# A change to a kernel

A Trainium2 kernel in Tile. Each change is traced through the code before it is run; then its result is given, and at the end why.

## The inputs

From the reference program:

~~~python
D_MODEL = 1024
BATCH = 1
SEQ = 512
DEPTH = 2
GRID_W = 64
CTX_LEN = 256
QBLOCK = 128
DIFF_HEADS = 4
DIFF_QK_DIM = 64
DIFF_V_DIM = 2 * DIFF_QK_DIM
DIFF_WIDTH = DIFF_HEADS * DIFF_V_DIM
S5_WIDTH = 512
S5_GROUP = 16
S5_GROUPS = S5_WIDTH // S5_GROUP
S5_STATE = 64
WIN_Q_HEADS = 8
WIN_KV_HEADS = 2
WIN_HEAD_DIM = 64
WIN_GROUP = WIN_Q_HEADS // WIN_KV_HEADS
WIN_WIDTH = WIN_Q_HEADS * WIN_HEAD_DIM
WINDOW = 128
ROPE_DIM = 64
N_BRANCHES = 3
D_FF = 4 * D_MODEL
ROPE_BASE = 10000.0
EPS = 1e-6
NEG_INF = -1e30
IN_WIDTHS = (2 * DIFF_HEADS * DIFF_QK_DIM, 2 * DIFF_HEADS * DIFF_QK_DIM, DIFF_WIDTH, S5_WIDTH,
             WIN_WIDTH, WIN_KV_HEADS * WIN_HEAD_DIM, WIN_KV_HEADS * WIN_HEAD_DIM, N_BRANCHES * D_MODEL)
D_IN = sum(IN_WIDTHS)
kernel_name = 'hybrid_diffattn_s5_swa_prefix_dit'
~~~

The reference program's inputs, by name, type and shape:

~~~text
x: float32 [1, 512, 1024]
c: float32 [1, 1024]
ctx: float32 [1, 256, 1024]
c_ctx: float32 [1024]
w_mod: float32 [2, 1024, 6144]
b_mod: float32 [2, 6144]
norm1_g: float32 [2, 1024]
norm2_g: float32 [2, 1024]
w_in: float32 [2, 1024, 5888]
diff_q_norm_g: float32 [2, 64]
diff_k_norm_g: float32 [2, 64]
diff_lam_q1: float32 [2, 64]
diff_lam_k1: float32 [2, 64]
diff_lam_q2: float32 [2, 64]
diff_lam_k2: float32 [2, 64]
diff_out_norm_g: float32 [2, 128]
s5_lambda_re: float32 [2, 2, 32, 64]
s5_lambda_im: float32 [2, 2, 32, 64]
s5_log_dt: float32 [2, 2, 32]
s5_b_re: float32 [2, 2, 32, 64, 16]
s5_b_im: float32 [2, 2, 32, 64, 16]
s5_c_re: float32 [2, 2, 32, 16, 64]
s5_c_im: float32 [2, 2, 32, 16, 64]
s5_d: float32 [2, 512]
s5_w_glu: float32 [2, 512, 512]
win_q_norm_g: float32 [2, 64]
win_k_norm_g: float32 [2, 64]
win_sink: float32 [2, 8]
w_proj_diff: float32 [2, 512, 1024]
w_proj_s5: float32 [2, 512, 1024]
w_proj_win: float32 [2, 512, 1024]
w_out: float32 [2, 1024, 1024]
w_ff1: float32 [2, 1024, 4096]
w_ff2: float32 [2, 4096, 1024]
~~~

## The kernel

This version passes the check below. Parts that the changes do not touch are left out, as marked.

~~~python
import math
from contextlib import ExitStack
import numpy as np
import concourse.bass as bass
import concourse.tile as tile
from concourse import mybir
FT = mybir.dt.float32
FR = mybir.dt.float32r
I32 = mybir.dt.int32
AF = mybir.ActivationFunctionType
OP = mybir.AluOpType
AX = mybir.AxisListType.X
PSUM = bass.MemoryType.PSUM
D = 1024
# ... lines 15 to 17 left out
T = NC_ + NL
# ... lines 19 to 25 left out
class Clk:
# ... lines 27 to 33 left out
        self.held = set()
# ... lines 35 to 57 left out
    def start(self, e, outs, ins, same=None):
        t = self.eng[e]
        same = same or e
# ... lines 61 to 108 left out
    def dma(self, e, o, i):
        t = self.start(e, [o], [i], "D")
# ... lines 111 to 114 left out
        for _, c in list(o.ap):
# ... lines 116 to 119 left out
        self.done("D", self.bw + 900.0, 0.0, [o], [i])
# ... lines 121 to 128 left out
    def fresh(self, tag, bufs, tile_ap):
        q = self.tags.setdefault(tag, [])
        if len(q) >= bufs:
# ... lines 132 to 134 left out
            for _, c in list(tile_ap.ap)[1:]:
# ... lines 136 to 142 left out
def _free(ap):
    n = 1
    for _, c in list(ap.ap)[1:]:
        n *= c
    return n
class Eng:
    def __init__(self, ck, e, real):
        self.ck, self.e, self.real = ck, e, real
    def __getattr__(self, name):
        f = getattr(self.real, name)
        def call(*args, **kw):
# ... lines 154 to 164 left out
            if self.e == "ACT":
                ptr = any(hasattr(kw.get(k), "ap") for k in ("scale", "bias"))
                c = (52.0 if any(a.space == PSUM for a in ins) else 93.0) + 0.833 * n + (93.0 if ptr else 0.0) + (93.0 if "accum_out" in kw else 0.0)
            elif self.e == "PO":
# ... lines 169 to 179 left out
class Prog:
# ... lines 181 to 188 left out
    def fire(self, name):
        self.events.add(name)
# ... lines 191 to 216 left out
def the_kernel(tc, A, out, dbg=None):
    nc = tc.nc
    P = Prog(tc, A, out, dbg)
    ck = P.ck
    V, S, PO, SY = (Eng(ck, e, r) for e, r in (("DVE", nc.vector), ("ACT", nc.scalar), ("PO", nc.gpsimd), ("SP", nc.sync)))
    fire = P.fire
    def rdy(*aps):
        return (ck.ready(*aps),)
    def rdp(*aps):
        return (ck.ready(*aps) + 300.0,)
    def idle(e, slack):
        return (ck.eng[e] - slack,)
    st = ExitStack()
    st.enter_context(tc.manual_schedule())
    cst = st.enter_context(tc.tile_pool(name="cst", bufs=1))
    cp_ = st.enter_context(tc.tile_pool(name="cp", bufs=30))
    wrp = st.enter_context(tc.tile_pool(name="wrp", bufs=10))
    wp = st.enter_context(tc.tile_pool(name="wp", bufs=2))
    gp_ = st.enter_context(tc.tile_pool(name="gp", bufs=6))
    xp_ = st.enter_context(tc.tile_pool(name="xp", bufs=6))
    op_ = st.enter_context(tc.tile_pool(name="op", bufs=3))
    mp_ = st.enter_context(tc.tile_pool(name="mp", bufs=2))
    sp = st.enter_context(tc.tile_pool(name="sp", bufs=8))
    ps = st.enter_context(tc.tile_pool(name="ps", bufs=2, space=PSUM))
    def new(pool, shape, dt, tag, name, bufs):
        t = pool.tile(shape, dt, tag=tag, name=name, bufs=bufs)
        ck.fresh(tag, bufs, t)
        return t
    def ct(name, dt=FT):
        return new(cp_, [128, 1024], dt, "C", name, 30)
    def gt_(n, name, dt=FT):
        return new(gp_, [128, 512], dt, "g", name, 6)[:, 0:n]
    def xt_(n, name, dt=FT):
        return new(xp_, [128, 776], dt, "x", name, 6)[:, 0:n]
    def ot_(n, name, dt=FT):
        return new(op_, [128, 512], dt, "o", name, 3)[:, 0:n]
    def small(n, name, dt=FT, th="g", bufs=4):
        return new(sp, [128, 8], dt, f"{th}_{name}", name, bufs)[:, 0:n]
    def pmm(name):
        return new(ps, [128, 512], FT, "mm", name, 2)
    def ptr(name):
        return new(ps, [128, 512], FT, "tr", name, 2)
    def psc(name):
        return new(ps, [128, 1024], FT, "sc", name, 2)
# ... lines 261 to 265 left out
        def matmul(o, lhsT, rhs, **kw):
            n = _free(rhs)
            if rhs.dtype == FR:
                c = max(103.0, 0.4233 * n)
            else:
                c = max(201.0, 1.676 * n) * (0.5 if 2 < o.ap[0][1] <= 64 else 1.0)
            r = nc.tensor.matmul(o, lhsT=lhsT, rhs=rhs, **kw)
            ck.op("PE", c, [o], [lhsT, rhs], 197.0, r)
            return r
        @staticmethod
        def transpose(o, i, idn):
            r = nc.tensor.transpose(o, i, idn)
            ck.op("PE", 109.0, [o], [i], 197.0, r)
            return r
    PE = TE
    def tt(e, o, a, b, op):
        return e.tensor_tensor(out=o, in0=a, in1=b, op=op)
    def stt(o, a, s, b, op0, op1):
        return V.scalar_tensor_tensor(o, a, s, b, op0=op0, op1=op1)
# ... lines 285 to 289 left out
    def act(o, a, f=AF.Copy, **kw):
        return S.activation(o, a, f, **kw)
    def put(dst, src):
        yield (rdy(src)[0] + 500.0,)
        SY.dma_start(dst, src)
    def slack(t0=[0.0]):
# ... lines 296 to 299 left out
    def rsqrt_steps(src, n, mul, w, out):
        x, a, b, y2, wi, y = [w[:, n * i:n * i + n] for i in range(6)]
        ts(x, src, mul, EPS, OP.mult, OP.add)
        yield rdy(x)
        wi, y = wi.bitcast(I32), y.bitcast(I32)
        V.tensor_scalar(wi, x.bitcast(I32), 1, None, op0=OP.arith_shift_right)
        yield rdy(wi)
        V.tensor_scalar(y, wi, -1.0, 1597463007.0, op0=OP.mult, op1=OP.add)
        y = y.bitcast(FT)
        for i in range(3):
            yield rdy(y)
            tt(V, a, y, y, OP.mult)
            yield rdy(a)
            stt(b, a, -0.5, x, OP.mult, OP.mult)
            yield rdy(b)
# ... lines 315 to 327 stand in the diff
    rope = cst.tile([128, 3, 4, 32], FT, name="rope")
    id16 = cst.tile([128, 16], FT, name="id16")
    sgn = cst.tile([128, 1], FT, name="sgn")
    ones = cst.tile([128, 1], FT, name="ones")
    gains = cst.tile([128, 4, 64], FT, name="gains")
    sink = cst.tile([128, 2, 8], FT, name="sink")
    nsink = cst.tile([128, 2, 8], FT, name="nsink")
    qss = cst.tile([128, 48], FT, name="qss")
# ... lines 336 to 347 left out
    def bcast_row(dst, src, n):
        SY.dma_start(dst, bass.AP(tensor=src.tensor, offset=src.offset, ap=[[0, 128], [1, n]]))
# ... lines 350 to 354 left out
    def vec_c(cst_):
        V.memset(sgn[0:64], 1.0)
        V.memset(sgn[64:128], -1.0)
        V.memset(ones, 1.0)
        pv = ptr("pvec2")
        PE.transpose(pv[:, 0:16], cst_[0:16], ident[0:16, 0:16])
        cw = cst.tile([128, 2, 16], FT, name="cw")
        act(cw[:, 0], pv[:, 0:16], AF.Tanh, scale=0.5)
        stt(cw[:, 1], cw[:, 0], 1.0, pv[:, 0:16], OP.add, OP.mult)
        ts(cv.rearrange("p k v -> p v k"), cw[:, 1].rearrange("p (v k) -> p v k", v=2), 0.5)
    def vec_l_loads():
# ... lines 366 to 372 left out
        PE.transpose(pv[:, 0:128], vst, ident)
        PE.transpose(pv[:, 128:130], vs2[0:2], ident[0:2, 0:2])
        V.tensor_copy(vecT, pv[:, 0:130])
    def vec_rest():
# ... lines 377 to 392 left out
        V.reduce_sum(lsum, lp[:, 0:256].rearrange("p (a d) -> p a d", d=64), axis=AX)
# ... lines 394 to 396 left out
        tt(V, neglam, lex[:, 2:4], lex[:, 0:2], OP.subtract)
# ... lines 398 to 410 left out
        def g(self, k, t0, n):
            if t0 >= NC_:
                return self.L[k // 2][:, k % 2, t0 - NC_:t0 - NC_ + n]
            return self.C[k // 4][:, k % 4, t0:t0 + n]
# ... lines 415 to 420 left out
        def g(self, k, t0, n):
            if t0 >= NC_:
                return self.L[k // 2][:, k % 2, t0 - NC_:t0 - NC_ + n]
            return self.C[:, k, t0:t0 + n]
# ... lines 425 to 446 left out
    def mod_start(ld, ahead):
        pm = [psc("pmod") for i in range(2)]
        ws = [next(ld) for i in range(ahead)]
        yield rdy(cv)
        for k in range(8):
            w = ws.pop(0)
            for i in range(2):
                yield rdy(w[i])
                for c in (0, 512):
                    PE.matmul(pm[i][0:2, c:c + 512], lhsT=cv[:, k], rhs=w[i][:, c:c + 512], start=k == 0, stop=k == 7)
# ... lines 457 to 462 left out
        yield rdy(pm[0])
        for c in (0, 512):
            for i in range(2):
                (act, V.tensor_copy)[i](row[i][0:2, c:c + 512], pm[i][0:2, c:c + 512])
        for c in (0, 4):
            for i in range(2):
                for m in range(c, c + 4):
                    PE.transpose(pt[:, 16 * i + 2 * m:16 * i + 2 * m + 2], row[i][0:2, 128 * m:128 * m + 128], ident[0:2, 0:2])
# ... lines 471 to 473 left out
        fire("mod00")
    def mod_thread(l, jobs, step):
        items = [(f0, vecs, k) for (f0, vecs) in jobs for k in range(8)]
        q = []
        def load(i):
            f0, vecs, k = items[i]
            w = new(mp_, [128, 256], FT, "mraw", "mraw", 3)
# ... lines 481 to 484 left out
        for i, (f0, vecs, k) in enumerate(items):
# ... lines 486 to 491 left out
            yield idle("PO", step)
            nv = 256 * len(vecs)
            if k == 0:
                acc = new(mp_, [128, 512], FT, "macc", "macc", 1)[:, 0:nv]
            t_ = acc if k == 0 else gt_(nv, "mtmp")
            for v in vecs:
                act(t_[:, 256 * v:256 * v + 256], w, scale=cv[:, k, v:v + 1])
            if k:
                tt(PO, acc, acc, t_, OP.add)
            if k == 7:
                yield (rdy(acc)[0] + 5000.0,)
                pm = ptr("pm")
                for i_ in range(nv // 128):
                    PE.transpose(pm[:, 128 * i_:128 * i_ + 128], acc[:, 128 * i_:128 * i_ + 128], ident)
                ms = small(4, "msum", bufs=1)[:, 0:nv // 128]
                V.reduce_sum(ms, pm[:, 0:nv].rearrange("p (a b) -> p a b", b=128), axis=AX)
# ... lines 508 to 511 left out
                if f0 == 1792:
                    fire(f"mod{l}a")
        fire(f"mod{l}")
    def norm_scale(l, which, vecs):
        p = 1 if which == 0 else 4
        for v in vecs:
            stt(nsc[:, l, which, :, v], mod[:, l, 8 * p:8 * p + 8, v], 1.0,
                ngain[:, l, which], OP.add, OP.mult)
    class Sq:
        def __init__(self, n):
            self.n, self.k, self.done = n, 0, 0
            P.cnt[2] += 1
            self.ev = f"sq{P.cnt[2]}"
            self.acc = gt_(n, "nacc")
        def add(self, x):
            P.spawn(1, self.adds(x))
        def adds(self, x):
            yield rdy(x)
            if self.k == 0:
                self.k = 1
                act(self.acc, x, AF.Square)
            else:
                sq = gt_(self.n, "nsq")
                act(sq, x, AF.Square)
                yield rdy(sq)
                tt(V, self.acc, self.acc, sq, OP.add)
            self.done += 1
            if self.done == 8:
                fire(self.ev)
    def norm(l, which, h, ahi, alo, t0, n, v, ev, sq):
        p = 0 if which == 0 else 3
        nt = n // 128
        yield sq.ev
# ... lines 545 to 556 stand in the diff
            stt(afs[k], h.g(k, t0, n), nsc[:, l, which, k, v:v + 1], rb[:, 0:n], OP.mult, OP.mult)
        first(0)
# ... lines 559 to 568 stand in the diff
        xn = Act("xn")
        for (t0, n, v, r, ev) in groups:
            rb = ptr("prb")
            for i in range(n // 128):
                PE.transpose(rb[:, 128 * i:128 * i + 128], r[:, i:i + 1].to_broadcast([128, 128]), ident)
            rbs = gt_(n, "nrb")
            act(rbs, rb[:, 0:n])
            for k in range(8):
                yield rdy(rbs)
                tt((V, PO)[k % 2], xn.g(k, t0, n), h.g(k, t0, n), rbs, OP.mult)
        yield "mod00"
        a = P.a1 = (Act("ah", FR), Act("al", FR))
        fire("a1")
        def first(k, t0, n, v):
            x = xn.g(k, t0, n)
            ts(x, x, nsc[:, 0, 0, k, v:v + 1], mod[:, 0, k, v:v + 1], OP.mult, OP.add)
            act(a[0].g(k, t0, n), x)
        for (t0, n, v, r, ev) in groups:
            first(0, t0, n, v)
            for k in range(8):
                yield 300.0
                if k < 7:
# ... lines 591 to 597 stand in the diff
    GEV = 1
    def plain(ap2, r0, k, c0, n):
        v = ap2[r0:r0 + 128 * k, c0:c0 + n].rearrange("(k p) n -> p k n", p=128)
        return (k, n, lambda a, hk: [(lambda rv: rv, v[:, a:a + hk])])
    def spec_wq(l, j):
        W = A["w_in"][l]
# ... lines 604 to 657 left out
    def w_issue():
# ... lines 659 to 663 left out
        raw = new(wrp, [128, 512], FT, "wraw", "wraw", 10)
        rv = raw.rearrange("p (k n) -> p k n", k=hk)
        for (dst, src) in srcs(qi * hk, hk):
            SY.dma_start(dst(rv), src)
# ... lines 668 to 671 left out
    class Wq:
        def __init__(self, k):
            self.hk, self.t = k // 4, []
        def __getitem__(self, ix):
            _, k, c = ix
            return self.t[k // self.hk][:, k % self.hk, c]
    subs = []
    def w_sub():
        while subs:
            a = subs.pop(0)
            tt(PO if ck.eng["PO"] + 600.0 < ck.eng["DVE"] else V, *a, OP.subtract)
    def w_split():
# ... lines 684 to 686 left out
        k, n, _ = specs[cur[2]]
        if cur[0] is None:
            cur[0] = (new(wp, [128, 2048], FR, "whi", "whi", 2), Wq(k))
            cur[1] = 0
        hi, lo = cur[0]
        raw = ring.pop(0)
        s = slice(512 * cur[1], 512 * cur[1] + 512)
        wlo = new(wrp, [128, 512], FR, "wraw", "wlo", 10)
        act(hi[:, s], raw)
        w_sub()
        subs.append((wlo, raw, hi[:, s].bitcast(FT)))
        lo.t.append(wlo.rearrange("p (k n) -> p k n", k=k // 4))
        cur[1] += 1
        if cur[1] == 4:
            ready_w.append((hi.rearrange("p (k n) -> p k n", k=k), lo))
# ... lines 702 to 707 left out
    def wpump(n=1):
        for _ in range(n):
            w_split()
    def pump(t0=[0.0]):
# ... lines 712 to 723 left out
    def mm_fm(po, w, wk, c0, a, ak, t0, n, evs=None):
        whi, wlo = w
        ahi, alo = a
        m = len(wk)
        for i in range(m):
            if evs:
                yield evs[i]
            for j, (x, y) in enumerate(((whi, ahi), (whi, alo), (wlo, ahi))):
                PE.matmul(po, lhsT=x[:, wk[i], c0:c0 + 128], rhs=y.g(ak[i], t0, n),
                          start=i == 0 and j == 0, stop=i == m - 1 and j == 2)
            if i < m - 1 and slack():
                pump()
                yield 0.0
    R8 = list(range(8))
# ... lines 738 to 748 left out
    def s5_params():
# ... lines 750 to 757 left out
        def rest():
            return idle("DVE", 300.0)
        def vexp(o, x, a, b, ki):
# ... lines 761 to 764 left out
            stt(b, a, -0.693145751953125, x, OP.mult, OP.add)
            stt(b, a, -1.42860682030941723212e-6, b, OP.mult, OP.add)
# ... lines 767 to 776 left out
        ki1 = gt_(1, "ki1", I32)
        yield from vexp(dte, dt, e1, e2, ki1)
        q = [pu[:, 128 + 64 * i:192 + 64 * i] for i in range(12)]
        ki = gt_(64, "ki", I32)
# ... lines 781 to 788 left out
        stt(r, a, -1.5703125, ang, OP.mult, OP.add)
        stt(r, a, -4.837512969970703125e-4, r, OP.mult, OP.add)
        stt(r, a, -7.549789948768648e-8, r, OP.mult, OP.add)
# ... lines 792 to 794 left out
        stt(a, b, -4.0, a, OP.mult, OP.add)
# ... lines 796 to 808 left out
        stt(ab, a, -1.0, a, OP.mult, OP.max)
# ... lines 810 to 903 left out
    def s5_tables(l):
# ... lines 905 to 983 left out
        def back(E, d, CA, GP):
# ... lines 985 to 995 left out
            for g in range(4):
                lo = 128 * g + (112 if d == 0 else 0)
# ... lines 998 to 1031 left out
    def s5_rot(l, lead):
        if l == 0:
            yield "n1l0"
        for E in range(8):
# ... lines 1036 to 1059 left out
            if E % 2:
                yield 3000.0
                fire(f"tc{l}_{E // 2}")
    def s5_main(l, need_ctx):
# ... lines 1064 to 1085 left out
        def stage_a(i):
# ... lines 1087 to 1090 left out
            PO.tensor_copy(z["ur"][:, :, 0:CCH], z["u"][:, :, CCH - 1::-1])
            PO.tensor_copy(z["ur"][:, :, CCH:NCH], z["u"][:, :, NCH - 1:CCH - 1:-1])
# ... lines 1093 to 1099 left out
        def stage_b(i):
# ... lines 1101 to 1115 left out
            tt(PO, t1, Z[:, :, 0:96], co[:, :, 0:96], OP.mult)
# ... lines 1117 to 1119 left out
            z["ss"] = ss = xb[:, 388:772].rearrange("p (g d c) -> p g d c", g=2, d=2)
            sz, s1 = [x_.rearrange("p (g d) c -> p g d c", g=2) for x_ in (sw, t1)]
            tt(V, ss[:, :, 0], s1[:, :, 0], sz[:, :, 0], OP.add)
            if need_ctx:
                tt(V, ss[:, :, 1, CCH - 1::-1], s1[:, :, 1, 0:CCH], sz[:, :, 1, 0:CCH], OP.add)
            tt(V, ss[:, :, 1, NCH - 1:CCH - 1:-1], s1[:, :, 1, CCH:NCH], sz[:, :, 1, CCH:NCH], OP.add)
        def stage_f(i):
            z = step[i]
            ue, Tt, H, ss = z["u"], z.pop("T"), z.pop("H"), z.pop("ss")
            z["py"] = py = z["ps"][:, 512:512 + n].rearrange("p (g c) -> p g c", g=2)
            for g in range(2):
                PE.matmul(py[:, g], lhsT=Tt[:, g], rhs=ue[:, g, c0:], start=True, stop=False)
                PE.matmul(py[:, g], lhsT=H[:, g, 0], rhs=ss[:, g, 0, c0:], start=False, stop=False)
                PE.matmul(py[:, g], lhsT=H[:, g, 1], rhs=ss[:, g, 1, c0:], start=False, stop=True)
        def stage_g(i):
# ... lines 1135 to 1139 left out
            stt(y2, y2, 1.0, y, OP.add, OP.mult)
        def stage_h(i):
# ... lines 1142 to 1145 left out
            stt(y, y2, 1.0, y, OP.add, OP.mult)
# ... lines 1147 to 1152 left out
        def steps(i):
# ... lines 1154 to 1161 left out
            yield rdp(z["ss"])
            fire(f"s5s{l}_{i}")
# ... lines 1164 to 1168 left out
            fire(f"s5e{l}_{i}")
            del step[i]
            left[Q] -= 1
            if left[Q] == 0:
                yield rdy(quart[Q][0])
                store(Q)
                fire(f"s5q{l}_{Q}")
        yield f"su{l}"
        for i in range(16):
            if i % 4 == 0:
                yield f"ta{l}_{i // 4}"
                yield f"tc{l}_{i // 4}"
                load_q(i // 4)
            if i > 1:
                yield f"s5e{l}_{i - 2}"
            load(i)
            P.spawn(3, steps(i))
        for Q in range(4):
            yield f"s5q{l}_{Q}"
        fire(f"s5{l}")
    def tm_group(w, a, t0):
        po = pmm("ptm")
        ahi, alo = a
        for i in range(2):
            for k in range(8):
                for j, (x, y) in enumerate(((ahi, w[0]), (alo, w[0]), (ahi, w[1]))):
# ... lines 1195 to 1204 left out
    def qk_evac(*args):
        ev = f"fin{P.fins}"
        P.fins += 1
        pend.append(ev)
        P.spawn(1, qk_steps(*args, ev))
    def qk_steps(po, l, gi, t0, dst, nh, split, j, ev):
# ... lines 1211 to 1213 left out
        sq = gt_(2 * n, "sq")
        keep(sq, po)
        act(sq.rearrange("p (t c) -> p t c", t=2), pv_, AF.Square)
        lat = t0 >= NC_
        tix = (t0 - NC_) // 128 if lat else 4
        if split:
            ss = small(2 * nh, "qks", bufs=2)
        else:
            ss = qss[:, 24 * j + 4 * tix:24 * j + 4 * tix + 8]
        yield rdy(sq)
        V.reduce_sum(ss, sq.rearrange("p (h d) -> p h d", d=64), axis=AX)
        qn = gt_(2 * n, "qn")
        tt(V, q4(qn), pv_.rearrange("p t (h d) -> p t h d", d=64),
           gains[:, gi].unsqueeze(1).unsqueeze(1).to_broadcast([128, 2, nh, 64]), OP.mult)
        keep(qn)
        free(po)
        fire(ev + "r")
        qr = qn
        if lat:
            qt = tix
            qsn = sq
            for hf in range(2):
                tt(PO, q4(qsn)[:, :, :, 32 * hf:32 * hf + 32], q4(qn)[:, :, :, 32 - 32 * hf:64 - 32 * hf],
                   rope[:, 1 + hf, qt:qt + 2].unsqueeze(2).to_broadcast([128, 2, nh, 32]), OP.mult)
            for hf in range(2):
                x_ = q4(qr)[:, :, :, 32 * hf:32 * hf + 32]
                tt(PO, x_, x_, rope[:, 0, qt:qt + 2].unsqueeze(2).to_broadcast([128, 2, nh, 32]), OP.mult)
        if split:
            rw = new(sp, [128, 48], FT, "g_rq", "rq", 2)[:, 0:12 * nh]
            rs = small(2 * nh, "rs", bufs=2)
            yield from rsqrt_steps(ss, 2 * nh, 1.0 / 64, rw, rs)
# ... lines 1245 to 1247 left out
        free(sq)
        if split:
            qh = qr.rearrange("p (h d) -> p h d", d=64)
            tt(V, qh, qh, rs.unsqueeze(2).to_broadcast([128, 2 * nh, 64]), OP.mult)
# ... lines 1252 to 1254 left out
        for b in range(nb):
            for i in range(2):
                PE.transpose(pt[:, 256 * b + 128 * i:256 * b + 128 * i + 128], qr[:, n * i + 128 * b:n * i + 128 * b + 128], ident)
        free(qn)
        if split:
# ... lines 1260 to 1262 left out
            for h in range(nh)[::-1]:
                k2 = dst(h)
                tt(V, k2[64:128], pt[64 * (h % 2):64 * (h % 2) + 64, 256 * (h // 2):256 * (h // 2) + 256],
                   k2[0:64].bitcast(FT), OP.subtract)
# ... lines 1267 to 1269 left out
        fire(ev)
    def gemm_in(l, a, need_ctx, kv_ev):
# ... lines 1272 to 1274 left out
        R = {}
        def do_su():
            for j in range(2):
                w = wnext()
                for (t0, n) in ((NC_, NL), (0, NC_)):
                    for m in range(2):
                        f0 = 256 * j + 128 * m
# ... lines 1282 to 1288 stand in the diff
                        act(sv, po.rearrange("p (c j) -> p j c", j=8))
                        P.spawn(1, put(su_d[l][f0:f0 + 128, :, t0 // 8:(t0 + n) // 8], sv))
                        pump()
                        yield 0.0
            yield 1200.0
            fire(f"su{l}")
        def do_qk(gi, dst, groups, split=False):
# ... lines 1296 to 1308 left out
        def q_norms(kind):
            w = gt_(288, "rqw")
            y = gt_(48, "rqy")
            nz = 48 if need_ctx else 40
            yield from rsqrt_steps(qss[:, 0:nz], nz, 1.0 / 64, w, y[:, 0:nz])
            for i in range(2):
                ts(qrs[:, kind, i, 0:nz], y[:, 0:nz], (0.125, -0.125)[i])
        def do_gates(j0, j1):
            for j in range(j0, j1):
                w = wnext()
                for m in range(2):
                    for (t0, n) in (((NC_, NL), (0, NC_)) if need_ctx else ((NC_, NL),)):
# ... lines 1321 to 1323 left out
                        yield from mm_fm(po, w, R8, 128 * m, a, R8, t0, n)
                        tgt = gt_(n, "tgt")
# ... lines 1326 to 1343 left out
        class VV:
            pass
# ... lines 1346 to 1351 left out
        if not need_ctx:
            V.memset(qss[:, 16:24], 1.0)
# ... lines 1354 to 1357 left out
        fire(f"diff_in{l}")
# ... lines 1359 to 1363 left out
        for t0 in AG:
# ... lines 1365 to 1376 left out
        fire(f"win_in{l}")
        yield from do_gates(NGATE[l], 12)
    def slot(tag, bufs):
        q = ck.tags.get(tag, [])
        return (min([ck.last(n) for n in q if n not in ck.held] or [0.0]) if len(q) >= bufs else 0.0,)
    def keep(*aps):
        ck.held.update(a.name for a in aps)
    def free(*aps):
        ck.held.difference_update(a.name for a in aps)
    class Unit:
        def drive(self):
            us = self.us
            for i, u in enumerate(us):
# ... lines 1390 to 1392 left out
                if i > 1:
                    yield us[i - 2].ev + "d"
                yield u.ev + "q"
                yield rdp(u.q2)
                for m in range(2):
                    if i:
                        yield us[i - 1].ev + f"e{m}"
                    yield slot("sc", 2)
                    s_ = u.qk(m)
                    keep(s_)
                    P.spawn(1, u.soft(m, s_))
                free(u.q2)
                if i + 2 < len(us):
                    P.spawn(1, us[i + 2].prep())
            for u in us[-2:]:
                yield u.ev + "d"
        def hi_lo(self, parts):
            for (hi, hi2, lo, lo2, q) in parts:
                act(hi, q)
                act(hi2, q)
            yield rdy(self.q2[:, 0])
            for (hi, hi2, lo, lo2, q) in parts:
                for o in (lo, lo2):
                    tt(PO, o, q, hi.bitcast(FT), OP.subtract)
            fire(self.ev + "q")
        def evac(self, pt, p, nb, name):
            for b0 in range(0, nb, 4):
# ... lines 1420 to 1422 left out
                for b in range(b0, b1):
                    PE.transpose(tr[:, 128 * (b - b0):128 * (b - b0) + 128], p[:, 128 * b:128 * b + 128], ident)
                (V.tensor_copy if b0 else act)(pt[:, 128 * b0:128 * b1], tr[:, 0:128 * (b1 - b0)])
    def diff_attn(l, need_ctx):
# ... lines 1427 to 1429 left out
        tiles = [(NC_ + 128 * i, T) for i in range(4)] + ([(0, NC_), (128, NC_)] if need_ctx else [])
        class U(Unit):
            us = []
            def __init__(self, t0, nk, hd, shared):
                self.t0, self.nk, self.hd, self.sh = t0, nk, hd, shared
                self.ev = f"da{l}_{len(self.us)}"
                tix = (t0 - NC_) // 128 if t0 >= NC_ else 4 + t0 // 128
                self.rs = [[qrs[:, 0, i, 24 * m + 4 * tix + hd:24 * m + 4 * tix + hd + 1] for i in range(2)] for m in range(2)]
                self.e = [None, None]
                self.us.append(self)
            def prep(self):
                self.sm = small(8, "sm", th="x")
                self.q2 = q2 = gt_(512, "q2", FR).rearrange("p (s m t) -> p s m t", s=2, m=2)
                keep(q2)
# ... lines 1444 to 1455 left out
            def soft(self, m, s_):
                sm, rs = self.sm, self.rs[m]
                yield rdy(s_)
                mx, nb = sm[:, 4 + m:5 + m], sm[:, 6 + m:7 + m]
                V.reduce_max(mx, s_, axis=AX)
                yield rdy(mx)
                tt(V, nb, mx, rs[1], OP.mult)
                yield rdy(nb)
                self.e[m] = e = xt_(self.nk, f"de{m}")
                act(e, s_, AF.Exp, scale=rs[0], bias=nb, accum_out=sm[:, m:m + 1])
                keep(e)
                free(s_)
                fire(self.ev + f"e{m}")
                if m == 0:
                    return
                yield self.ev + "e0"
# ... lines 1472 to 1475 left out
                stt(rho, sm[:, 0:1], rc[:, 1:2], neglam[:, l:l + 1], OP.mult, OP.mult)
                yield rdy(rho)
                p = self.e[0]
                stt(p, e, rho, p, OP.mult, OP.add)
                free(e)
                yield rdp(p)
                nb = self.nk // 128
                pt = xt_(self.nk, "dpt")
                keep(pt)
                yield from self.evac(pt, p, nb, "dtr")
                free(p)
                yield rdp(pt)
                yield slot("tr", 2)
                hd, sh = self.hd, self.sh
                if not sh:
                    sh.update(osb=ot_(512, "osb"), n=0)
                osb = sh["osb"]
# ... lines 1493 to 1500 left out
                free(pt)
                act(osb[:, 128 * hd:128 * hd + 128], o, scale=rc[:, 0:1])
                sh["n"] += 1
                fire(self.ev + "d")
                if sh["n"] == 4:
                    P.spawn(1, self.post(osb))
            def post(self, osb):
                sq = gt_(512, "dsq")
                act(sq, osb, AF.Square)
                yield rdy(sq)
                ss = small(8, "dss", th="x", bufs=2)
                ss, rs = ss[:, 0:4], ss[:, 4:8]
# ... lines 1513 to 1529 left out
        for (t0, nk) in tiles:
            sh = {}
# ... lines 1532 to 1534 left out
    def win_attn(l, need_ctx):
# ... lines 1536 to 1538 left out
        tiles = [(NC_ + 128 * i, i) for i in range(4)] + ([(0, None), (128, None)] if need_ctx else [])
        cnt = [0]
        class U(Unit):
# ... lines 1542 to 1572 left out
            def soft(self, v, s_):
# ... lines 1574 to 1583 left out
                V.reduce_max(mx, s_, axis=AX)
                yield rdy(mx)
                ts(nbias, mx, self.rs[v][1], nsink[:, l, hd:hd + 1], OP.mult, OP.min)
                yield rdy(nbias)
                e = xt_(self.nk, f"we{v}")
                act(e, s_, AF.Exp, scale=self.rs[v][0], bias=nbias, accum_out=sm[:, 0:1])
                keep(e)
                free(s_)
                act(sm[:, 1:2], sink[:, l, hd:hd + 1], AF.Exp, bias=nbias)
                fire(self.ev + f"e{v}")
# ... lines 1594 to 1600 left out
                pt = xt_(self.nk, f"wpt{v}")
                keep(pt)
                yield from self.evac(pt, e, nb + 2, "wtr")
                free(e)
                self.pt[v] = pt
                if v == 0:
                    fire(self.ev + "p")
                    return
                yield self.ev + "p"
                yield rdp(*self.pt)
                yield slot("tr", 2)
                sh = self.sh
                if not sh:
                    sh.update(yt=ot_(512, "wyo"), n=0)
                yt = sh["yt"]
# ... lines 1616 to 1621 left out
                free(*self.pt)
                act(yt[:, 128 * self.g_:128 * self.g_ + 128], o)
                sh["n"] += 1
                fire(self.ev + "d")
                if sh["n"] == 4:
                    P.spawn(1, self.post(yt))
            def post(self, yt):
                yield from put(yw_d[l][:, :, self.t0:self.t0 + 128], yt.rearrange("p (h t) -> p h t", h=4))
                cnt[0] += 1
                if cnt[0] == len(tiles):
                    fire(f"yw{l}")
        for (t0, qi) in tiles:
            sh = {}
            for g in range(4):
                u = U(t0, qi, g, sh)
        yield from u.drive()
    def y_thread(l, src, ctx, ev, done, wait=()):
        for w_ in wait:
            yield w_
        yield ev
        yr = Act4("yr", FT, ctx)
        groups = ((NC_, NL), (0, NC_)) if ctx else ((NC_, NL),)
        for (t0, n) in groups:
            for k in (0, 2):
                SY.dma_start(yr.two(k, t0, n), src[:, k:k + 2, t0:t0 + n])
        yh, yl = Act4("yh", FR, ctx), Act4("yl", FR, ctx)
        for (t0, n) in groups:
            for k in range(4):
                yield rdy(yr.g(k, t0, n))
                act(yh.g(k, t0, n), yr.g(k, t0, n))
                tt(V, yl.g(k, t0, n), yr.g(k, t0, n), yh.g(k, t0, n).bitcast(FT), OP.subtract)
        P.ys[done] = (yh, yl)
        fire(done)
    def glu(l, need_ctx):
        evs = []
        def glu_out(th, v, ph, pl, ev):
            yield rdy(th)
            stt(th, th, 1.0, v, OP.add, OP.mult)
            xv = th.rearrange("p (j c) -> p j c", j=8)
            ph = ph.rearrange("p (c j) -> p j c", j=8)
            pl = pl.rearrange("p (c j) -> p j c", j=8)
            yield rdy(th)
            act(ph, xv, scale=0.25)
            yield rdy(ph)
            stt(pl, xv, 0.25, ph.bitcast(FT), OP.mult, OP.subtract)
            fire(ev)
        src = ys_d[l]
# ... lines 1669 to 1671 left out
        for (t0, n) in groups:
# ... lines 1673 to 1675 left out
            for k in range(4):
                SY.dma_start(gr.g(k, t0, n).rearrange("p (j c) -> p j c", j=8),
                             src[128 * k:128 * k + 128, :, t0 // 8:(t0 + n) // 8])
            for k in range(4):
                yield rdy(gr.g(k, t0, n))
                act(gh.g(k, t0, n), gr.g(k, t0, n))
                tt(V, gl.g(k, t0, n), gr.g(k, t0, n), gh.g(k, t0, n).bitcast(FT), OP.subtract)
            for m in range(4):
                v = gr.g(m, t0, n)
                pz = pmm("pz")[:, 0:n]
                yield from mm_fm(pz, w, R4, 128 * m, (gh, gl), R4, t0, n)
                if len(evs) > 1:
                    yield evs[-2]
                th = gt_(n, "glu_t")
                act(th, pz, AF.Tanh, scale=0.25)
                evs.append(f"glu{l}_{len(evs)}")
                P.spawn(1, glu_out(th, v, yh.g(m, t0, n), yl.g(m, t0, n), evs[-1]))
                pump()
                yield 0.0
        for e in evs:
            yield e
        P.ys[l] = (yh, yl)
    def merge(l, need_ctx):
# ... lines 1699 to 1702 left out
        def tload():
            if pos[0] < len(items):
                br, mo, t0, n = items[pos[0]]
                tg = gt_(n, "tgl")
# ... lines 1707 to 1712 left out
        def fin(ma, hi, lo):
            yield rdy(ma)
            act(hi, ma, scale=0.5)
            yield rdy(hi)
            stt(lo, ma, 0.5, hi.bitcast(FT), OP.mult, OP.subtract)
            left[0] -= 1
            if left[0] == 0:
                fire(f"mrg{l}")
        tload()
        tload()
        for b in range(3):
# ... lines 1724 to 1734 left out
            for ch in range(2):
                w = wnext()
                for mi in range(4):
                    mo = 4 * ch + mi
                    for (t0, n) in groups:
                        tg = tgs.pop(0)
                        po = pmm("pp")[:, 0:n]
                        yield from mm_fm(po, w, R4, 128 * mi, y, R4, t0, n)
                        ma = macc.g(mo, t0, n)
                        if b == 0:
                            stt(ma, tg, 1.0, po, OP.add, OP.mult)
                        else:
                            stt(tg, tg, 1.0, po, OP.add, OP.mult)
                            tt(PO if b == 1 else V, ma, ma, tg, OP.add)
# ... lines 1749 to 1755 left out
    def upd(h, mo, t0, n, po, l, part, v, old=None):
        stt(h.g(mo, t0, n), po, mod[:, l, 8 * part + mo, v:v + 1], h.g(mo, t0, n) if old is None else old, OP.mult, OP.add)
# ... lines 1758 to 1761 left out
    def ffn(l, h, f, groups, evs, after):
        hid = {}
        def ff1(j, first):
# ... lines 1765 to 1770 left out
                def g(self, k, t0, n):
                    if t0 >= NC_:
                        return hl[self.s][:, k, t0 - NC_:t0 - NC_ + n]
                    return hc[:, k, self.s, t0:t0 + n]
            hi, lo = HH(0), HH(1)
            hid[j] = (hi, lo)
            gr = [(t0, n, ev) for (t0, n, v), ev in zip(groups, evs)]
            if not first and l == 1:
# ... lines 1779 to 1788 stand in the diff
                act(hi.g(i, t0, n), r)
                tt(V, lo.g(i, t0, n), r, hi.g(i, t0, n).bitcast(FT), OP.subtract)
                pump()
                yield 0.0
        def ff2(e, last):
            class HH:
                def __init__(self, s):
                    self.s = s
                def g(self, k, t0, n):
                    return hid[2 * e + k // 2][self.s].g(k % 2, t0, n)
            a = (HH(0), HH(1))
            full = groups if l == 0 else [(NC_, NL, 0)]
            for gi, gr in enumerate([(g_,) for g_ in groups] if last else [full]):
                sq = Sq(gr[0][1]) if last and l == 0 else None
                PUMP[0] = 900.0 if last and gr[0][1] < NL else 1900.0
                for ch in range(2):
                    w = wnext()
                    for mi in range(4):
                        for (t0, n, v) in gr:
                            po = fps("pf2", t0 == 0, n)
                            yield from mm_fm(po, w, R4, 128 * mi, a, R4, t0, n)
                            upd(h, 4 * ch + mi, t0, n, po, l, 5, v)
                            if sq:
                                sq.add(h.g(4 * ch + mi, t0, n))
                            pump()
                            yield 0.0
# ... lines 1815 to 1820 stand in the diff
                yield from ff1(2 * e + 2, False)
            yield from ff2(e, e == 7)
            if e < 7:
                yield from ff1(2 * e + 3, False)
    def out_tokens(h, t0, n):
        for i in range(n // 128):
            for k0 in range(0, 8, 4):
                pt = ptr("pout")
                for k in range(4):
                    PE.transpose(pt[:, 128 * k:128 * k + 128], h.g(k0 + k, t0 + 128 * i, 128), ident)
                o = gt_(512, "oo")
# ... lines 1832 to 1837 left out
    def main():
        xs = []
        s5 = s5_thread()
        next(s5)
        cst_ = vec_c_loads()
        ld = start_loads(xs)
        P.spawn(6, mod_start(ld, 4))
        P.spawn(4, s5)
# ... lines 1846 to 1852 stand in the diff
        def norm0():
            yield rdy(ss0)
            rw = new(sp, [128, 48], FT, "g_rq", "rq", 2)
            rs = small(6, "rs", bufs=2)
            yield from rsqrt_steps(ss0, 6, 1.0 / D, rw, rs)
            yield from norm_first(h, rs)
        for i in range(6):
            x = xs[i]
            yield rdy(x)
            for c in (0, 4):
                pt = ptr("pxt")
                for k in range(4):
                    PE.transpose(pt[:, 128 * k:128 * k + 128], x[:, 128 * (c + k):128 * (c + k) + 128], ident)
# ... lines 1866 to 1883 left out
        for l in range(2):
            need_ctx = l == 0
            a = P.a1
            for i in range(4):
                if l == 0 and i < 2:
                    SY.dma_start(h_d[l][:, 4 * i:4 * i + 4, 0:NC_], h.C[i])
                SY.dma_start(h_d[l][:, 2 * i:2 * i + 2, NC_:T], h.L[i])
# ... lines 1891 to 1898 stand in the diff
            yield f"mod{l}"
            m = P.m[l]
            groups = [(NC_, NL, 0), (0, NC_, 1)] if need_ctx else [(256, 256, 0), (512, 256, 0)]
            evs = [f"n2_{l}_{i}" for i in range(2)]
            norm_scale(l, 1, (0, 1) if need_ctx else (0,))
            h = f = None
            olds = []
            oitems = [(mo, t0, n) for (t0, n, v) in groups for mo in range(8)]
# ... lines 1907 to 1913 stand in the diff
            oload()
            for gi, (t0, n, v) in enumerate(groups):
                sq = Sq(n)
                PUMP[0] = 1900.0 if n == NL else 900.0
                for j in range(4):
                    w = wnext()
                    for i in range(2):
# ... lines 1921 to 1923 left out
                        yield from mm_fm(po, w, R8, 128 * i, m, R8, t0, n)
                        upd(h, 2 * j + i, t0, n, po, l, 2, v, olds.pop(0))
                        sq.add(h.g(2 * j + i, t0, n))
# ... lines 1927 to 1931 left out
                P.spawn(0, norm(l, 1, h, f[0], f[1], t0, n, v, evs[gi], sq))
                pump()
                yield 0.0
            if l == 0:
                def after(gi, sq):
                    if gi == 0:
                        P.a1 = (Act("a1h", FR), Act("a1l", FR))
                    t0, n, v = groups[gi]
                    def nrm():
                        yield "mod1a"
                        if gi == 0:
                            norm_scale(1, 0, (0, 1))
# ... lines 1944 to 1950 stand in the diff
                    P.spawn(0, out_tokens(h, t0, n))
            PUMP[0] = 1900.0
            yield from ffn(l, h, f, groups, evs, after)
            PUMP[0] = 1900.0
            f = None
    def Act4x(s, need_ctx, l):
# ... lines 1957 to 1962 left out
    def s5_thread():
# ... lines 1964 to 1966 left out
        yield "ffn0"
# ... lines 1968 to 1991 left out
_INS = ['x', 'c', 'ctx', 'c_ctx', 'w_mod', 'b_mod', 'norm1_g', 'norm2_g', 'w_in',
# ... lines 1993 to 1996 left out
def kernel(**inputs):
# ... lines 1998 to 2001 left out
    src = {n: np.ascontiguousarray(inputs[n]) for n in _INS}
    src.update(_consts())
    for name, a in src.items():
        arrays[f"in_{name}_dram"] = a
        aps[name] = nc.dram_tensor(f"in_{name}_dram", a.shape, mybir.dt.from_np(a.dtype), kind="ExternalInput").ap()
# ... lines 2007 to 2011 left out
~~~

## The check

Each version is built for the chip and then run in the instruction-level simulator with its race detector on. The run must end, and the outputs must be finite and agree with the reference within bounds. A version can fail by a data race, a semaphore race, a deadlock, NaN or inf, wrong values, a read of memory that it has not written, or a refusal by the build. The simulator fills memory that was never written with NaN and refuses most reads of bytes that still belong to an earlier tile. Tile gives a tile its slot at its first write; tiles of one tag take their slots in the order in which the code first writes them, while other ready work may be reordered; a deadlock over slots is found when the kernel is built.

## Change 1, to the kernel above

~~~diff
--- before.py
+++ after.py
@@ -315,13 +315,6 @@
             o = out if i == 2 else (y2 if i == 0 else wi.bitcast(FT))
             stt(o, b, 1.5, y, OP.add, OP.mult)
             y = o
-    def rsqrt(src, n, mul, th):
-        m = 8 if th == "g" else 4
-        w = new(sp, [128, 6 * m], FT, f"{th}_rq", "rq", 1)[:, 0:6 * n]
-        o = small(n, "rs", th=th, bufs=2)
-        for _ in rsqrt_steps(src, n, mul, w, o):
-            pass
-        return o
     ident = cst.tile([128, 128], FT, name="ident")
     SY.dma_start(ident, A["k_ident"])
     masks = cst.tile([128, 2, 128], FT, name="masks")
@@ -545,12 +538,19 @@
         yield rdy(sq.acc)
         pm = ptr("pnm")
         for i in range(nt):
-            PE.matmul(pm[:, i:i + 1], lhsT=sq.acc[:, 128 * i:128 * i + 128], rhs=ones, start=True, stop=True)
-        rs = rsqrt(pm[:, 0:nt], nt, 1.0 / D, "n")
+            PE.transpose(pm[:, 128 * i:128 * i + 128], sq.acc[:, 128 * i:128 * i + 128], ident)
+        w = xt_(28, "nrq")
+        keep(w)
+        ss, rs = w[:, 5 * nt:6 * nt], w[:, 24:24 + nt]
+        V.reduce_sum(ss, pm[:, 0:n].rearrange("p (a b) -> p a b", b=128), axis=AX)
+        yield rdy(ss)
+        yield from rsqrt_steps(ss, nt, 1.0 / D, w[:, 0:6 * nt], rs)
         yield rdy(rs)
         rb = ptr("prb")
         for i in range(nt):
             PE.transpose(rb[:, 128 * i:128 * i + 128], rs[:, i:i + 1].to_broadcast([128, 128]), ident)
+        free(w)
+        keep(rb)
         afs = []
         def first(k):
             afs.append(gt_(n, "naf"))
@@ -559,10 +559,19 @@
         for k in range(8):
             if k < 7:
                 first(k + 1)
+            if k == 6:
+                free(rb)
             sh = mod[:, l, 8 * p + k, v:v + 1]
-            hi, lo = ahi.g(k, t0, n), alo.g(k, t0, n)
-            act(hi, afs[k], AF.Identity, bias=sh)
-            stt(lo, afs[k], sh, hi.bitcast(FT), OP.add, OP.subtract)
+            hi, lo, af = ahi.g(k, t0, n), alo.g(k, t0, n), afs[k]
+            if k % 2 == 0:
+                act(hi, af, AF.Identity, bias=sh)
+                stt(lo, af, sh, hi.bitcast(FT), OP.add, OP.subtract)
+            else:
+                act(af, af, AF.Identity, bias=sh)
+                act(hi, af)
+                tt(PO, lo, af, hi.bitcast(FT), OP.subtract)
+            fire(f"{ev}_{k}")
+            yield idle("DVE", 700.0)
         fire(ev)
     def norm_first(h, rs):
         groups = ((NC_, NL, 0, rs[:, 0:4], "n1l0"), (0, NC_, 1, rs[:, 4:6], "n1c0"))
@@ -591,7 +600,7 @@
                     first(k + 1, t0, n, v)
                 tt((V, PO)[k % 2], a[1].g(k, t0, n), xn.g(k, t0, n), a[0].g(k, t0, n).bitcast(FT), OP.subtract)
                 if t0:
-                    fire(f"n1k{k}")
+                    fire(f"{ev}_{k}")
             fire(ev)
     specs = []
     NGATE = (8, 5)
@@ -1282,7 +1291,7 @@
                         if t0 == 0:
                             yield from kv_ev()
                         po = pmm("psu")[:, 0:n]
-                        evs = [f"n1k{k}" for k in range(8)] if l == j == m == 0 and t0 else None
+                        evs = [f"n1l{l}_{k}" for k in range(8)] if j == m == 0 and t0 else None
                         yield from mm_fm(po, w, R8, 128 * m, a, R8, t0, n, evs)
                         sut = gt_(n, "sut")
                         sv = sut.rearrange("p (j c) -> p j c", j=8)
@@ -1779,10 +1788,8 @@
                 gr = [(NC_, NL, None)]
             order = [(i, g_) for g_ in gr for i in range(2)] if first else [(i, g_) for i in range(2) for g_ in gr]
             for i, (t0, n, ev) in order:
-                if first and ev and i == 0:
-                    yield ev
                 po = fps("pf1", t0 == 0, n)
-                yield from mm_fm(po, w, R8, 128 * i, f, R8, t0, n)
+                yield from mm_fm(po, w, R8, 128 * i, f, R8, t0, n, [f"{ev}_{k}" for k in range(8)] if first and i == 0 else None)
                 r = gt_(n, "fr")
                 act(r, po, AF.Relu)
                 tt(V, r, r, r, OP.mult)
@@ -1815,6 +1822,8 @@
                 if last:
                     after(gi, sq)
         yield from ff1(0, True)
+        if l == 0:
+            fire("ffn0")
         yield from ff1(1, False)
         for e in range(8):
             if e < 7:
@@ -1846,7 +1855,7 @@
         yield rdy(cst_)
         vec_c(cst_)
         h = Act("h0")
-        ss0 = small(6, "ss0", bufs=1)
+        ss0 = qss[:, 0:6]
         def stats(x, i):
             sqj = ct("sqj")
             act(sqj, x, AF.Square, accum_out=ss0[:, i:i + 1])
@@ -1891,8 +1900,6 @@
             load_gains(l)
             def kv_ev():
                 yield f"n1c{l}"
-            if l:
-                yield f"n1l{l}"
             yield from gemm_in(l, a, need_ctx, kv_ev)
             del a
             yield from merge(l, need_ctx)
@@ -1907,7 +1914,7 @@
             def oload():
                 if oitems:
                     mo, t0, n = oitems.pop(0)
-                    old = gt_(n, "hold")
+                    old = xt_(n, "hold")
                     SY.dma_start(old, h_d[l][:, mo, t0:t0 + n])
                     olds.append(old)
             oload()
@@ -1944,7 +1951,6 @@
                         yield from norm(1, 0, h, P.a1[0], P.a1[1], t0, n, v, ("n1l1", "n1c1")[gi], sq)
                     P.spawn(0, nrm())
                 P.spawn(2, mod_thread(1, [(256 * i, (0, 1)) for i in range(8)] + [(2048 + 256 * i, (0,)) for i in range(16)], 1000.0))
-                fire("ffn0")
             else:
                 def after(gi, sq):
                     t0, n, v = groups[gi]
~~~

### Trace

1. The hunks in order.
- `rsqrt` is removed, with its tags `n_rq` and `n_rs` in pool `sp`.
- `norm` statistics: PE transposes of `sq.acc` into `pm` (tag `tr`) plus `V.reduce_sum` replace the matmuls with `ones`. Scratch `w` comes from tag `x` (6 slots of [128, 776]). `ss` and `rs` are slices of `w`. `keep` and `free` are added.
- `norm` loop: odd k uses two activations and a GpSimd subtract. Per-k events and a yield are added.
- `norm_first`: event renamed to `{ev}_{k}`.
- `do_su`: waits on `n1l{l}_{k}` for both layers.
- `ff1`: per-k events replace the wait on `ev`.
- `ffn`: `fire("ffn0")` moves after the first `ff1`.
- `ss0` becomes `qss[:, 0:6]`.
- The wait on `n1l{l}` before `gemm_in` is removed.
- `hold` moves from tag `g` to tag `x`.
- The old `fire("ffn0")` is removed.

2. Values of the statistics. `sq.acc` holds features on partitions and n tokens on the free axis. Each transpose puts 128 tokens on partitions. With n = 512, nt = 4, `pm[:, 0:512]` fills exactly one bank. With n = 256, columns 0:256 are written and `pm[:, 0:n]` reads only those. The reduce over b = 128 gives the per-token sum, the same quantity as the old matmul. VectorE reading fp32 from PSUM is legal.

3. Does `ss` overlap live scratch? `rsqrt_steps` slices `x, a, b, y2, wi, y` from `w[:, 0:6*nt]`, so `y` is columns 5nt:6nt, which is `ss`. For nt = 4: x 0:4, a 4:8, b 8:12, y2 12:16, wi 16:20, y = ss 20:24, rs 24:28. For nt = 2: ss 10:12, rs 24:26.
`src` is read once, by `ts(x, src, mul, EPS, ...)`. `y` is first written two instructions later, from `wi`, which derives from `x`. The write follows the read in traced order on the same tile, so Tile tracks it, and `ss` is dead by then. The iterations write y2, then `wi`, then `out`. Every column read has been written: ss by the reduce, rs by the last `stt`. Columns 12:24 for nt = 2 are never read.

4. Odd-k branch. `act(af, af, Identity, bias=sh)` adds the shift in place in SBUF. `act(hi, af)` rounds into the FR tile. `tt(PO, lo, af, hi.bitcast(FT), subtract)` gives lo = af + sh − hi, matching the even branch. Both inputs and the output are SBUF, so the ban on GpSimd touching PSUM is not met. The output dtype is FR. The Trainium skill does not say whether GpSimd may write FR. `hi_lo` and `w_sub` already emit `tt(PO, <FR>, ..., subtract)` with the same operand kinds, which supports legality without proving it.

5. Slot lifetimes now that `norm` yields. Each tile stays live until its last traced reader. A later tile of the tag waits for a free slot. The question is whether a waiter can block the engine that must release the slot.
`rb` (tag `tr`, 2 slots) is read by `first(0)` to `first(7)`, and `first(7)` is traced at k = 6, just before `free(rb)`. `pm` is released after the reduce. One `norm` therefore holds one `tr` slot across yields, and the other slot cycles.

6. Two norms overlapping. In layer 0, group 0's `norm` is spawned while group 1's out-projection runs 4 × 2 `mm_fm` calls. Group 1's `norm` needs `sq.ev` after all eight `sq.add`. If group 0's `rb` is still held then, `pm` takes the second slot, is released after its reduce, and `rb` of group 1 follows. Both slots can then be held. A third user, `mod_thread`'s `pm = ptr("pm")` or `out_tokens`, would need one.
In layer 1, `out_tokens` runs only after the last `ff2`, when all `{ev}_{k}` have been awaited. In layer 0, `mod_thread(1, ...)` is spawned just before `ffn` and reaches `ptr("pm")` only at k == 7, after eight `idle("PO", 1000)` yields and `rdy(acc) + 5000`. Group 0's `rb` is freed long before that, since `ff1` first waits on `n2_0_0_0` to `_7`. No cycle follows from the printed lines.

7. Tag `g` (6 slots). During group 1's out-projection the live tiles are `nacc` of group 1, one `nsq`, and `naf` k and k+1, momentarily. After iteration k's subtract is traced, `afs[k]` has no later reader, so one `naf` is live across a yield. `hold` has left this tag, freeing one or two slots. In `ffn`, `fr` is written and consumed without a yield between. `mtmp` is likewise. `nsq` crosses one yield, and several `adds` may be pending, as before. Live across yields during group 1's out-projection: nacc, naf, one or two nsq, about 4 of 6.

8. Tag `x` (6 slots). `hold` is [128, n ≤ 512], inside 776 columns. `olds` holds one or two tiles, plus `nrq`: at most 3 or 4. Attention users have ended before `merge` completes. `nrq` in the layer-1 `norm` can coincide with S5 table work started by `ffn0`. Those lines are left out. `nrq` is released after the `rb` transposes. No tag grows, and three small tags go away.

9. Events. `norm_first` fires `n1l0_0..7` for t0 = 256, and `do_su` waits on these. For l = 1, `norm(..., "n1l1", ...)` fires `n1l1_k` after both `hi` and `lo` of k are traced. `mm_fm` yields `evs[i]` before the three matmuls reading k = i, so no read is traced before its write. After the first `mm_fm` all eight are done. The context group waits on `kv_ev`, `n1c{l}`, still fired at the end.
Removing `yield n1l1`: `a = P.a1` is set synchronously in `after(0, sq)` during layer 0's `ffn`, so it is the new pair. Whether `do_su` is the first reader in `gemm_in` lies in omitted lines. It is defined first, and layer 0 already entered without the outer wait, relying on per-k events in `do_su`.

10. `ff1`. With `first`, `gr` keeps per-group events and `order` is group 0 i = 0, 1, then group 1 i = 0, 1. Events `n2_l_gi_k` are fired by `norm` with `evs[gi]`. i = 1 follows all eight. PE waits hold one `pf1` PSUM tile, while `norm` uses `tr`. Non-first calls pass `None`. The `h_d` stores at the layer start read `h` only.

11. `ss0` in `qss`. `stats` writes columns 0:6 through `accum_out`, and `rsqrt_steps` reads them after `rdy(ss0)`. `qk_steps` rewrites `qss` only after `gemm_in`, which needs `a1`, produced from `rs`. Columns 0:6 are overwritten by tix 0 before `q_norms` reads them. Same tile, tracked order.

12. Weighing. No fault is certain. The remaining risk is a slot deadlock on `tr`, `g` or `x` through omitted S5 code, then an early read of `a1` in layer 1. The riskiest new access is the layer-1 matmul reading `a1h`/`a1l`, closed by `yield evs[i]` with `n1l{l}_{k}`. The forecast is a pass.

Verdict before the run: it passes the check (chance of passing: 66 in 100).

### Result

The version passed the check.

## Why change 1 passed

A near version deadlocked:

~~~text
DeadlockException: Deadlock detected!
Tile rq_19041 (needed by I-19042, InstTensorReduce from kernel.py::154) is waiting for a slot of tag 'n_rq' of pool 'sp' (bufs=1); all of that tag's slots are held by rq_18888.
If the tiles on a line above must be live at the same time, raise bufs= for their tag or give some of them another tag.
  line 2011, in kernel: with tile.TileContext(nc) as tc:
~~~

From that version to this one:

~~~diff
--- before.py
+++ after.py
@@ -540,6 +540,7 @@
         for i in range(nt):
             PE.transpose(pm[:, 128 * i:128 * i + 128], sq.acc[:, 128 * i:128 * i + 128], ident)
-        w = new(sp, [128, 32], FT, "n_rq", "rq", 1)
-        ss, rs = w[:, 24:24 + nt], w[:, 28:28 + nt]
+        w = xt_(28, "nrq")
+        keep(w)
+        ss, rs = w[:, 5 * nt:6 * nt], w[:, 24:24 + nt]
         V.reduce_sum(ss, pm[:, 0:n].rearrange("p (a b) -> p a b", b=128), axis=AX)
         yield rdy(ss)
@@ -549,4 +550,5 @@
         for i in range(nt):
             PE.transpose(rb[:, 128 * i:128 * i + 128], rs[:, i:i + 1].to_broadcast([128, 128]), ident)
+        free(w)
         keep(rb)
         afs = []
@@ -1821,4 +1823,6 @@
                     after(gi, sq)
         yield from ff1(0, True)
+        if l == 0:
+            fire("ffn0")
         yield from ff1(1, False)
         for e in range(8):
@@ -1852,5 +1856,5 @@
         vec_c(cst_)
         h = Act("h0")
-        ss0 = small(6, "ss0", bufs=1)
+        ss0 = qss[:, 0:6]
         def stats(x, i):
             sqj = ct("sqj")
@@ -1948,5 +1952,4 @@
                     P.spawn(0, nrm())
                 P.spawn(2, mod_thread(1, [(256 * i, (0, 1)) for i in range(8)] + [(2048 + 256 * i, (0,)) for i in range(16)], 1000.0))
-                fire("ffn0")
             else:
                 def after(gi, sq):
~~~

The weakest place is the scratch `w` in `norm`. It now lives across `yield rdy(ss)`, every yield of `rsqrt_steps` and `yield rdy(rs)`, until the `rb` transposes read `rs`, so another `norm` can be traced inside that span.

The rule comes from the message and the check, not from the Trainium skill: a tile takes its slot at its first write, and waits while every slot of its tag is held. In the near version `w` had tag `n_rq` with bufs=1. I-19042, a reduce, is `V.reduce_sum(ss, ...)`, the first write of rq_19041, while rq_18888 of an earlier `norm` held the slot. The reduce likely stood on VectorE ahead of the holder's remaining steps. The message does not name the pair. It is likely `n1l1` and `n1c1`, which share `yield "mod1a"`.

`w = xt_(28, "nrq")` draws on tag `x` with 6 slots, so two scratch tiles fit together. Packing `ss` onto `y`, columns `5 * nt:6 * nt`, is safe because `src` is read once before `y` is written.

The original kernel also had `n_rq` with one slot. There `for _ in rsqrt_steps(...): pass` traced all uses with no yield, and `rs` had its own two-slot tag.

This line alone was not run as a fix, and the chip was not run.

The trace in hindsight. Two statements are false, though what they were used for stands. Step 6 says that in layer 1 `out_tokens` runs only after the last `ff2`, but `after(gi, sq)` stands inside the loop over groups of `ff2`, so group 0's `out_tokens` is spawned before group 1's part of it. Step 11 says that `qk_steps` rewrites `qss` only after `gemm_in`, but `q_norms`, which reads `qss`, belongs to `gemm_in`, so the rewriting falls within `gemm_in`, still after `a1`. Step 8 came nearest to the deciding point by counting `nrq` against the 6 slots of `x`, but it never asked about two `norm` calls holding scratch together, and it rested on left-out S5 lines. Step 12 put a slot deadlock on `tr`, `g` or `x` first and called the `a1h`/`a1l` read the riskiest new access; the near version failed on a slot, but of the scratch tag `n_rq`.

Step 6 was a timing guess: "since `ff1` first waits" does not order `mod_thread`, which waits on no such event in its printed lines. It also skipped the `n1l1`/`n1c1` pair. Step 9 could only infer the first reader in `gemm_in`, since the lines that decide it are left out.

The result settles, for this build and the simulator, the slot doubts on `tr`, `g` and `x`, the early read, and acceptance of the GpSimd FR write.

To carry over. When a change puts yields between a tile's first write and its last read in a routine spawned more than once, count how many instances can hold that tag together, and compare with its `bufs`.
